# A change to a kernel

A Trainium2 kernel in Tile. Each change is traced through the code before it is run; then its result is given, and at the end why.

## The inputs

From the reference program:

~~~python
D_MODEL = 1024
BATCH = 1
SEQ = 512
DEPTH = 1
MIX_WIDTH = D_MODEL
GMLP_WIDTH = MIX_WIDTH // 2
RWKV_WIDTH = MIX_WIDTH - GMLP_WIDTH
HEAD_DIM = 64
GMLP_HEADS = GMLP_WIDTH // HEAD_DIM
RWKV_HEADS = RWKV_WIDTH // HEAD_DIM
CHUNK = 128
DECAY_LORA = 32
ICLR_LORA = 32
GATE_LORA = 96
RWKV_PROJ = 3 * RWKV_WIDTH + DECAY_LORA + ICLR_LORA + GATE_LORA
IN_WIDTH = 2 * GMLP_WIDTH + RWKV_PROJ
N_GROUPS = 4
EXPERTS_PER_GROUP = 8
N_EXPERTS = N_GROUPS * EXPERTS_PER_GROUP
TOP_K = 2
EXPERT_HIDDEN = 512
MOE_BLOCK = 128
RMS_EPS = 1e-6
LN_EPS = 1e-5
GN_EPS = 64e-5
DEPTH_2 = 2
PLE_DIM = 256
N_EVEN = (DEPTH_2 + 1) // 2
N_ODD = DEPTH_2 // 2
SSD_HEADS = 16
SSD_HEAD_DIM = 64
SSD_INNER = SSD_HEADS * SSD_HEAD_DIM
SSD_GROUPS = 2
SSD_HPG = SSD_HEADS // SSD_GROUPS
SSD_STATE = 128
SSD_CONV = 4
SSD_CHUNK = 128
SSD_XBC = SSD_INNER + 2 * SSD_GROUPS * SSD_STATE
SC_DIM = 1024
SC_CONV = 3
MIX_IN = SSD_INNER + SSD_XBC + SSD_HEADS + 3 * SC_DIM
MIX_OUT = SSD_INNER + SC_DIM
def setup_inputs(seed=0):
    out = dict(first_inputs(seed))
    for name, value in second_inputs(seed + 1).items():
        if name != "x":
            out[name + "_2"] = value
    return out
def setup_inputs(seed=0):
    import zlib
    import numpy as np
    out = dict(_drawn_inputs(seed))
    spreads = {}
    factors = {'ada_b': 4.974,
     'norm1_g': 3.462,
     'gmlp_ln_w': 7.621,
     'gmlp_ln_b': 29.05,
     'gmlp_bs': 3.46,
     'rwkv_w2': 6.962,
     'rwkv_a0': 2.727,
     'rwkv_k_k': 26.138,
     'rwkv_k_a': 5.449,
     'rwkv_gn_w': 27.071,
     'rwkv_gn_b': 46.335,
     'norm2_g': 3.524,
     'router_group_b': 8.0,
     'router_expert_b': 22.628,
     'ssd_conv_b_2': 8.0,
     'ssd_d_2': 4.399,
     'ssd_norm_w_2': 29.595,
     'b_qkv_2': 8.0,
     'attn_sinks_2': 8.0,
     'b_o_2': 5.052,
     'b_ple_gate_2': 8.0}
    for name, (base, spread) in spreads.items():
        noise = np.random.default_rng([zlib.crc32(name.encode()), seed]).standard_normal(out[name].shape)
        drawn = base * np.exp(spread * noise) if base else spread * noise
        out[name] = jnp.asarray(drawn.astype(out[name].dtype))
    for name, factor in factors.items():
        out[name] = (out[name] * factor).astype(out[name].dtype)
    return out
~~~

## The kernel

This version passes the check below. Parts that the changes do not touch are left out, as marked.

~~~python
import math
from contextlib import ExitStack
from itertools import zip_longest
import numpy as np
import concourse.bass as bass
import concourse.tile as tile
from concourse import mybir
F32 = mybir.dt.float32
F32R = mybir.dt.float32r
BF16 = mybir.dt.bfloat16
I32 = mybir.dt.int32
U32 = mybir.dt.uint32
AF = mybir.ActivationFunctionType
OP = mybir.AluOpType
AX = mybir.AxisListType
PSUM = bass.MemoryType.PSUM
T = 512
WT = 1024
D = 1024
DC = D // 128
E05 = math.exp(-0.5)
ALPHA = 4.0 ** 0.25
PV = {}
_pv_n = 0
def _pv(name, cols):
    global _pv_n
    PV[name] = (_pv_n, cols)
    _pv_n += cols
# ... lines 29 to 36 left out
NPV = _pv_n
_zr = 1024
WIN_GROUPS = [np.arange(_zr + 1536, _zr + 1664), np.arange(_zr + 1568, _zr + 1696)]
# ... lines 40 to 43 left out
WIN_HEAD = [((0, 1), range(4)), ((2, 3), range(4)), ((4,), range(8)), ((0, 1), range(4, 8)), ((2, 3), range(4, 8))]
WOUT_A = 6
def k_split(n, kk=8):
    return [min(WT // n, kk - k) for k in range(0, kk, WT // n)]
def pack_cols(w, groups):
    out = []
    for g in groups:
        k = 0
        for kt in k_split(len(g), w.shape[0] // 128):
            out.append(w[k * 128:(k + kt) * 128][:, g].reshape(kt, 128, len(g)).transpose(1, 0, 2).reshape(128, -1))
            k += kt
    return np.concatenate(out, axis=1)
CONST = {}
# ... lines 57 to 59 left out
    ph, q64 = p % 64, np.arange(64)[None, :]
# ... lines 61 to 92 left out
CONSTS = {n: _const_array(n) for n in ("c0", "c1", "c2", "c3")}
QPERM = np.concatenate([np.arange(64 * h, 64 * h + 64) for c_ in range(2) for i_ in range(4)
# ... lines 95 to 98 left out
    def pv(v):
        return np.asarray(v).reshape(-1, 128).T
# ... lines 101 to 148 left out
class Core:
    def __init__(self, tc, ctx, A):
        self.tc, self.nc, self.A, self.ctx = tc, tc.nc, A, ctx
        nc = self.nc
        pool = lambda **k: ctx.enter_context(tc.tile_pool(**k))
        self.cp = pool(name="cp", bufs=1)
        self.psx = None
        self.pvt = self.cp.tile([128, NPV], F32, name="pvt")
        nc.sync.dma_start(self.pvt, A["pv"])
        self.cst = {}
        self.const("c0", self.cp)
    def const(self, n, pool):
        self.cst[n] = pool.tile([128, CONSTS[n].shape[1]], F32, name="cst_" + n)
        self.nc.sync.dma_start(self.cst[n], self.A[n])
    def c(self, n):
        w, o, m = CONST[n]
        return self.cst[w][:, o:o + m]
    def pv(self, n, i=None):
        o, m = PV[n]
        return self.pvt[:, o:o + m] if i is None else self.pvt[:, o + i:o + i + 1]
    def open_x(self):
        self.xs = ExitStack()
        self.xp = self.xs.enter_context(self.tc.tile_pool(name="xp", bufs=1, side="right", reuse_waits="tile"))
        self.x = self.xp.tile([128, DC, T], F32, name="x")
    def close_x(self):
        self.xs.close()
    def banks(self, **n):
        if self.psx:
            self.psx.close()
        self.psx = ExitStack()
        self.ctx.push(self.psx)
        self.psp = {k: self.psx.enter_context(self.tc.tile_pool(name="ps_" + k, bufs=v, space=PSUM))
                    for k, v in n.items()}
    def weights(self, es, raw, hi, lo):
        self.raw, self.hip, self.lop = ([es.enter_context(self.tc.tile_pool(name=n, bufs=b, reuse_waits="tile"))]
                                        for n, b in (("raw", raw), ("hip", hi), ("lop", lo)))
    def mm(self):
        return self.psp["mm"].tile([128, T], F32, name="mm")
    def aux(self, tag="aux"):
        return self.psp[tag].tile([128, T], F32, name=tag)
    def wtile(self, pools, dt, name):
        return pools[0].tile([128, WT], dt, name=name)
    def load(self, src, kt, n):
        r = self.wtile(self.raw, F32, "raw")
        self.nc.sync.dma_start(r[:, :kt * n].rearrange("p (k n) -> p k n", k=kt), src)
        return r, kt, n
    def conv(self, r, kt, n):
        nc = self.nc
        m = kt * n
        hi, lo = self.wtile(self.hip, F32R, "whi"), self.wtile(self.lop, F32R, "wlo")
        nc.scalar.activation(hi[:, :m], r[:, :m], AF.Copy)
        nc.vector.tensor_tensor(lo[:, :m], r[:, :m], hi[:, :m], op=OP.subtract)
        return [(hi[:, i * n:(i + 1) * n], lo[:, i * n:(i + 1) * n]) for i in range(kt)]
    def prep(self, src, kt, n):
        return self.conv(*self.load(src, kt, n))
    def prep_cols(self, w, c0, n, k0=0, kn=None):
        kn = kn or w.shape[0] // 128
        per = WT // n
        out = []
        k = k0
        while k < k0 + kn:
            kt = min(per, k0 + kn - k)
            out += self.prep(w[k * 128:(k + kt) * 128, c0:c0 + n].rearrange("(k p) n -> p k n", p=128), kt, n)
            k += kt
        return out
    def mm3(self, ps, w, xh, xl, start, stop):
        nc = self.nc
        h, l = w
        nc.tensor.matmul(ps, h, xh, start=start, stop=False)
        nc.tensor.matmul(ps, h, xl, start=False, stop=False)
        nc.tensor.matmul(ps, l, xh, start=False, stop=stop)
    def split(self, src, xh, xl):
        self.nc.scalar.activation(xh, src, AF.Copy)
        self.nc.vector.tensor_tensor(xl, src, xh, op=OP.subtract)
    def linear(self, ws, x, evac, k_outer=False):
        n = ws[0][0].shape[1]
        nm = n // 128
        K = len(ws)
# ... lines 227 to 240 left out
    def rsqrt(self, v, r0, tmp=None):
        nc = self.nc
        nc.scalar.activation(r0, v, AF.Abs_reciprocal_sqrt)
        if tmp is None:
            nc.vector.tensor_tensor(v, v, r0, op=OP.mult)
            nc.vector.scalar_tensor_tensor(v, v, -0.5, r0, op0=OP.mult, op1=OP.mult)
        else:
            nc.scalar.activation(tmp, r0, AF.Square)
            nc.vector.scalar_tensor_tensor(v, v, -0.5, tmp, op0=OP.mult, op1=OP.mult)
        nc.vector.scalar_tensor_tensor(r0, v, 1.5, r0, op0=OP.add, op1=OP.mult)
        return r0
class Weave:
    HOP = 0.15
    def __init__(self, tc):
        self.tc = tc
        self.now, self.done, self.tasks, self.beats, self.free = 0.0, set(), [], [], dict(v=0.0, a=0.0)
    def add(self, name, gen, after=(), pace=None, lead=0.0):
        self.tasks.append(dict(name=name, gen=gen, after=set(after), ready=None, pace=pace, lead=lead))
    def beat(self, gen, start, period):
        self.beats.append([start, period, gen])
    def then(self, ops):
        at = self.now
        for op in ops.split():
            at = max(at + self.HOP, self.free[op[0]]) + float(op[1:])
            self.free[op[0]] = at
        return at + self.HOP if ops else at
    def run(self, until=None):
# ... lines 268 to 292 left out
    def end(self):
        for b in self.beats:
            for _ in b[2] or ():
                pass
def rms(K, t, xs):
    nc, c = K.nc, K.c
    ss = K.aux()
    for k in range(DC):
        sq = t(k % 2)
        nc.scalar.activation(sq, xs[k], AF.Square)
        nc.tensor.matmul(ss, c("ones"), sq, start=(k == 0), stop=(k == DC - 1))
    v = t(2)
    nc.vector.tensor_scalar(v, ss, 1.0 / D, 1e-6, op0=OP.mult, op1=OP.add)
    return K.rsqrt(v, t(3), t(0))
def first(K, dbg):
    tc, nc, A = K.tc, K.nc, K.A
    K.banks(mm=2, aux=2, inv=1, ix=1, it=1, seq=1)
    es = ExitStack()
    K.weights(es, 3, 3, 3)
    pool = lambda **k: es.enter_context(tc.tile_pool(**k))
    act = pool(name="act", bufs=8)
    er = ExitStack()
    rw = er.enter_context(tc.tile_pool(name="rw", bufs=1))
    rw2 = er.enter_context(tc.tile_pool(name="rw2", bufs=3))
    rt_ = ExitStack()
    rt = rt_.enter_context(tc.tile_pool(name="rt", bufs=2))
    t = lambda n: rt.tile([128, T], F32, name="s_" + n, bufs=2)
# ... lines 320 to 323 left out
    for h in range(2):
        for i in range(4):
            k = 4 * h + i
            xt = act.tile([128, T], F32, name="xl")
            nc.sync.dma_start(xt, A["xT"][128 * k:128 * k + 128, :])
            xin.append(xt)
    mod = K.cp.tile([128, 48], F32, name="mod")
    def ada_half(f):
        acc = rw.tile([128, 512], F32, name="acc")
# ... lines 333 to 354 left out
    def ada_steps(c0, n):
        acc = rw.tile([128, n], F32, name="acc")
# ... lines 357 to 363 left out
        ps = K.aux()
# ... lines 365 to 370 left out
    def modulate(f):
        G = K.cp.tile([128, 4], F32, name=f"nG{f}")
        nc.vector.scalar_tensor_tensor(G, mod[:, 8 + 4 * f:12 + 4 * f], 1.0, pv("norm1_g")[:, 4 * f:4 * f + 4],
                                       op0=OP.add, op1=OP.mult)
        for i in range(4):
# ... lines 376 to 378 left out
            xh = act.tile([128, T], F32R, name="xh")
            xl = act.tile([128, T], F32R, name="xl")
# ... lines 381 to 390 left out
    def win_head(i):
        return K.prep(A["w_in"][:, i * WT:(i + 1) * WT].rearrange("p (k n) -> p k n", k=8), 8, 128)
    def win(g):
        n = len(WIN_GROUPS[g])
        ws, o = [], off[g]
        for kt in k_split(n):
            ws += K.prep(A["w_in"][:, o:o + kt * n].rearrange("p (k n) -> p k n", k=kt), kt, n)
            o += kt * n
        return ws
    def wout(m):
        if m < 8:
            o = m * WOUT_A * 128
            return K.prep(A["w_out_a"][:, o:o + WOUT_A * 128].rearrange("p (k n) -> p k n", k=WOUT_A), WOUT_A, 128)
        m -= 8
        return K.prep(A["w_out_b"][m * 128:(m + 1) * 128, None, :], 1, 1024)
# ... lines 406 to 408 left out
    AHEAD = 2
    def take():
        while todo and len(made) < AHEAD + 1:
            made.append(todo.pop(0)())
        return made.pop(0)
    omm = rw.tile([128, 14], F32, name="omm")
    o = PV["mu_l0"][0]
    nc.vector.tensor_scalar(omm, pvt[:, o:o + 14], -1.0, 1.0, op0=OP.mult, op1=OP.add)
    oka = rw.tile([128, 4], F32, name="oka")
    nc.vector.tensor_scalar(oka, pv("k_a"), -1.0, 1.0, op0=OP.mult, op1=OP.add)
    def shift(ps, out, name, i):
        col = PV[name][0] + i
        nc.scalar.activation(out, ps, AF.Copy, scale=omm[:, col - o:col - o + 1])
        nc.vector.scalar_tensor_tensor(out[:, 1:], ps[:, :T - 1], pvt[:, col:col + 1], out[:, 1:],
                                       op0=OP.mult, op1=OP.add)
    wa2 = rw.tile([64, 512], F32, name="wa2")
    nc.gpsimd.dma_start(wa2, A["wa2"])
    g2 = rw.tile([128, 512], F32, name="g2")
    nc.gpsimd.memset(g2[:32], 0.0)
    nc.gpsimd.dma_start(g2[32:], A["g2"])
    lx = rw.tile([128, T], F32, name="lx")
    lg = rw.tile([128, T], F32, name="lg")
    heads = [K.mm(), K.mm(), K.aux("inv"), K.aux("ix"), K.aux("it")]
    def head(ms, f, tiles):
        for i in range(4):
            for m in ms:
                w = tiles[m][i] if m < 4 else tiles[m][4 * f + i]
                K.mm3(heads[m], w, *h[4 * f + i], start=(f + i == 0), stop=(f + i == 4))
                yield
# ... lines 438 to 440 left out
    for ms in ((0, 1), (2, 3), (4,)):
# ... lines 442 to 449 left out
    tiles = [t0[:4], t0[4:], t1[:4], t1[4:], tv]
# ... lines 451 to 456 left out
    Z = {}
    yT = {}
    keep = lambda n: rw2.tile([128, T], F32, name="q_" + n)
    for _ in head((2, 3, 4), 1, tiles):
        pass
    for m in range(3):
        Z[0, m] = rt.tile([128, T], F32, name="z_" + "rkv"[m])
        shift(heads[2 + m], Z[0, m], ("mu_r", "mu_k", "mu_v")[m], 0)
    def lin_pair(j):
        for m in range(3):
            ws = take()
            ps = K.mm()
            for k in range(8):
                K.mm3(ps, ws[k], *h[k], start=(k == 0), stop=(k == 7))
                if k < 7:
                    yield (0.64, "", "a0.95 v1.13") if k == 0 else (0.64, "")
            o = rt.tile([128, T], F32, name="z_" + "rkv"[m])
            shift(ps, o, ("mu_r", "mu_k", "mu_v")[m], j)
            Z[j, m] = o
            yield (0.64, "", "a0.57 v0.66") if m < 2 else (0.64, "a0.57 v0.66")
    c8 = lambda t: t.rearrange("p (c t) -> p c t", t=64)
    HS = (slice(0, 64), slice(64, 128))
    CC = [slice(i * 64, (i + 1) * 64) for i in range(8)]
    mb = lambda n, w=8: c(n)[:, None, :].to_broadcast([128, w, 64])
    ST = {}
    def prod(l, r, same=False, bank="aux"):
        ps = K.aux(bank)
        for cc in CC:
            for s in HS:
                nc.tensor.matmul(ps[s, cc], l[s, cc], r[s] if same else r[s, cc], start=True, stop=True)
        return ps
    def tok(src, o):
        ps = K.aux()
        for cc in CC:
            for s in HS:
                nc.tensor.matmul(ps[s, cc], src[s, cc], c("i64")[s], start=True, stop=True)
        nc.scalar.activation(o, ps, AF.Copy)
        return o
    def rwkv_a(j):
        r, k, v = Z[j, 0], Z[j, 1], Z[j, 2]
        js = slice(j * 128, (j + 1) * 128)
        ps = K.aux()
        nc.tensor.matmul(ps, wa2[:32, js], lx[:32], start=True, stop=True)
        sg = t("sg")
        nc.scalar.activation(sg, ps, AF.Sigmoid, bias=pv("w0", j))
        yield 0.43, "", "a1.85"
        ps = K.aux()
        nc.tensor.matmul(ps, wa2[32:64, js], lx[32:64], start=True, stop=True)
        a = t("a")
        nc.scalar.activation(a, ps, AF.Sigmoid, bias=pv("a0", j))
# ... lines 507 to 515 left out
        fc = rw2.tile([128, 8], F32, name="q_fc")
        nc.vector.tensor_tensor(fc[:, :7, None], c8(dm)[:, :7, 63:64], c8(cs)[:, 1:, 31:32], op=OP.add)
        nc.vector.tensor_tensor(sg, dm, sg, op=OP.subtract)
        ps = K.aux()
# ... lines 520 to 530 left out
        art = rw2.tile([128, 8, 2, 64], F32, name="q_art")
# ... lines 532 to 539 left out
        nt = rw.tile([128, T], F32, name="s_nt", bufs=2)
# ... lines 541 to 570 left out
        ps = K.aux()
        nc.tensor.matmul(ps, c("bd"), k2, start=True, stop=True)
        bon = keep("bon")
        nc.vector.tensor_tensor(bon, ps, v, op=OP.mult)
        yield 0.85, "", "v0.6"
        S = keep("S")
        nc.scalar.activation(S, prod(ktt, vt), AF.Copy)
        yield 1.28, "", "a0.5"
        U, y1 = keep("U"), rw2.tile([128, T], F32, name="q_y1", bufs=4)
        nc.scalar.activation(U, prod(aak, vt), AF.Copy)
        yield 1.28, "", "a0.5"
        nc.scalar.activation(y1, prod(vt, ark), AF.Copy)
        yield 1.28, "", "a0.5"
        ST[j].update(art=art, bon=bon, btt=btt, S=S, arb=arb, U=U, y1=y1, fc=fc)
    def part(t, sz, w):
        return t.rearrange("p (c b u s) -> p c b u s", c=8, u=2, s=sz)[:, :, :, w, :]
    def rwkv_inv(j):
        nt = ST[j]["nt"]
        X, XT = rw.tile([128, T], F32, name="s_X"), keep("XT")
        nc.vector.tensor_tensor(c8(XT), c8(nt), mb("lv1"), op=OP.mult)
        nc.vector.tensor_tensor(c8(XT), c8(XT), mb("i64"), op=OP.add)
        ps = prod(nt, c("i64"), same=True, bank="inv")
# ... lines 593 to 595 left out
        for sz in (2, 4, 8, 16, 32):
            P = rw.tile([128, T], F32, name="s_P")
# ... lines 598 to 607 left out
    def rwkv_seq(j):
        q = ST[j]
        art, btt, S, U, XT, fc = q["art"], q["btt"], q["S"], q["U"], q["XT"], q["fc"]
        for ch in range(8):
# ... lines 612 to 620 left out
            for s in HS:
                nc.tensor.matmul(ps[s, :64], XT[s, cc], U[s, cc], start=True, stop=True)
            nc.scalar.activation(U[:, cc], ps[:, :64], AF.Copy)
            yield 0.15, "a0.3"
            if ch < 7:
# ... lines 626 to 634 left out
    def rwkv_out(j):
        q = ST[j]
        art, S, U, arb = q["art"], q["S"], q["U"], q["arb"]
        js = slice(j * 128, (j + 1) * 128)
        py = K.aux()
        for ch in range(8):
# ... lines 641 to 648 left out
        nc.vector.tensor_tensor(y, py, y, op=OP.add)
        ps = K.aux()
# ... lines 651 to 653 left out
        sq = rw.tile([128, T], F32, name="o_sq")
        nc.scalar.activation(sq, y, AF.Square)
        ps = K.aux()
        nc.tensor.matmul(ps, c("bd"), sq, start=True, stop=True)
        nc.vector.tensor_scalar(sq, ps, 1.0 / 64, 64e-5, op0=OP.mult, op1=OP.add)
        ri = K.rsqrt(sq, rw.tile([128, T], F32, name="o_ri"))
# ... lines 660 to 663 left out
        ps = K.aux()
        nc.tensor.matmul(ps, g2[:, js], lg, start=True, stop=True)
        nc.vector.tensor_tensor(y, y, ps, op=OP.mult)
    vn = []
    def gmlp_v(q):
        wv = take()
        for b in range(4):
            ps = K.mm()
            bs = slice(b * 128, (b + 1) * 128)
            for k in range(8):
                xh, xl = h[k]
# ... lines 675 to 680 left out
            if q == 0:
                vn.append(rw.tile([128, 512], F32, name="vn", bufs=4))
# ... lines 683 to 686 left out
            st = rw2.tile([128, 6], F32, name="gst")
            nc.vector.bn_stats(st, v)
            ag = rw2.tile([128, 2], F32, name="gag")
            nc.vector.bn_aggr(ag, st)
            sd = rw2.tile([128, 1], F32, name="gsd")
            nc.vector.tensor_scalar(sd, ag[:, 1:2], 1e-5, None, op0=OP.add)
            rs = K.rsqrt(sd, rw2.tile([128, 1], F32, name="grs"))
            nc.vector.tensor_scalar(v, v, ag[:, 0:1], rs, op0=OP.subtract, op1=OP.mult)
    gm = []
    def gmlp_u():
# ... lines 697 to 714 left out
        for m in range(4):
            ws = take()
            ps = K.mm()
            for k in range(8):
                K.mm3(ps, ws[k], *h[k], start=(k == 0), stop=(k == 7))
                yield (0.64, "", "a0.95 v1.13") if k == 0 else (0.64, "")
            u = t("bt")
# ... lines 722 to 737 left out
    def fin(i, y):
        xh = act.tile([128, T], F32R, name="xh")
        xl = act.tile([128, T], F32R, name="xl")
        K.split(y, xh, xl)
        yT[i] = (xh, xl)
    def add_x(m, ps):
        nc.vector.scalar_tensor_tensor(K.x[:, m, :], ps, mod[:, 16 + m:17 + m], K.x[:, m, :], op0=OP.mult, op1=OP.add)
    def out_a():
        for m in range(8):
            ws = take()
            ps = K.mm()
            for k in range(WOUT_A):
                K.mm3(ps, ws[k], *yT[k], start=(k == 0), stop=(k == WOUT_A - 1))
                yield (0.64, "", "a0.95 v1.13") if k == 0 else (0.64, "")
            add_x(m, ps)
# ... lines 753 to 755 left out
        after = [DENSE[i - 1] for i in [DENSE.index(n)] if i] + dict(L2=["A0"], L3=["A1"], u=["A3"]).get(n, [])
# ... lines 757 to 768 left out
    for k in range(DC):
        nc.sync.dma_start(K.x[:, k, :], A["xT"][128 * k:128 * k + 128, :])
    w.run("O1")
    fin(4, ST[0]["y1"])
# ... lines 773 to 778 left out
    wb = [take()[0], take()[0]]
    K.banks(mm=4, aux=4)
    K.ss = K.aux()
    sqs = []
    def square():
        nc.tensor.matmul(K.ss, c("ones"), sqs[0], start=(len(done) == 0), stop=(len(done) == 7))
        done.append(sqs.pop(0))
    done = []
    for m in range(8):
        ps = K.mm()
        ms = slice(m * 128, m * 128 + 128)
        for i in range(2):
            K.mm3(ps, (wb[i][0][:, ms], wb[i][1][:, ms]), *yT[6 + i], start=(i == 0), stop=(i == 1))
        add_x(m, ps)
        if m > 1:
            square()
        sqs.append(rw.tile([128, T], F32, name="o_sq" if m % 2 else "o_ri"))
# ... lines 796 to 798 left out
    K.mod = mod
# ... lines 800 to 803 left out
DENSE = ["L1", "v0", "L2", "v1", "L3", "u"]
LEAD = dict(A=0.0, I=0.0, Q=15.5, O=16.8)
PACE = dict(L1=1.6, v0=0.91, L2=1.52, v1=3.16, L3=2.5, u=1.35, out=1.98)
BIG = 1.0e6
SLOTS = 2 * T
BLK = 96
MORE = 10
def moe(K, dbg):
    tc, nc, A = K.tc, K.nc, K.A
    c, pv, mod = K.c, K.pv, K.mod
    ET = mybir.EngineType
    K.mid = K.ctx.enter_context(tc.tile_pool(name="mid", bufs=1))
    es = ExitStack()
    K.weights(es, 6, 7, 7)
    pool = lambda **k: es.enter_context(tc.tile_pool(reuse_waits="tile", **k))
    mo = pool(name="mo", bufs=1)
    mo2 = pool(name="mo2", bufs=2)
    xsort = mo.tile([128, DC, SLOTS + BLK], F32, name="xsort")
    K.const("c2", mo)
    wg0 = []
    h2d = tc.dram_tile([T, D], F32, name="h2d")
    yd = tc.dram_tile([2 * T, D], F32, name="yd")
    rwt = mo.tile([128, DC, 36], F32, name="rwt")
    nc.gpsimd.dma_start(rwt, A["rw"].rearrange("(k p) n -> p k n", p=128))
    rbt = mo.tile([128, 1], F32, name="rbt")
    nc.gpsimd.dma_start(rbt[:36], A["rb"])
    one16, bef16 = mo.tile([128, 128], BF16, name="one16"), mo.tile([128, 128], BF16, name="bef16")
    nc.scalar.activation(one16, c("ones"), AF.Copy)
    nc.scalar.activation(bef16, c("before"), AF.Copy)
    gate0 = A["moe_gate"][0].rearrange("(p k) n -> p k n", p=128)
    def weights(name, e):
        src = A["moe_" + name][e]
        if len(src.shape) == 3:
            src = src.rearrange("o k n -> (o k) n")
        src = src.rearrange("(p k) n -> p k n", p=128)
        kt = WT // src.shape[2]
        hs = []
        for k in range(0, src.shape[1], kt):
            hs += K.prep(src[:, k:k + kt, :], kt, src.shape[2])
        return hs
    raw0 = [K.load(gate0[:, k:k + 2, :], 2, 512) for k in range(0, 8, 2)]
    er = ExitStack()
    rt = er.enter_context(tc.tile_pool(name="rt", bufs=1, reuse_waits="tile"))
    h2 = rt.tile([128, DC, T], F32, name="h2")
    ps_l = K.mm()
    v = rt.tile([128, T], F32, name="n0")
    nc.vector.tensor_scalar(v, K.ss, 1.0 / D, 1e-6, op0=OP.mult, op1=OP.add)
    r = K.rsqrt(v, rt.tile([128, T], F32, name="n1"), rt.tile([128, T], F32, name="n2"))
    G = mo.tile([128, DC], F32, name="nG")
# ... lines 853 to 858 left out
    LT = rt.tile([36, T], F32, name="LT")
    nc.scalar.activation(LT, ps_l[:36], AF.Identity, bias=rbt[:36])
    ps_l = K.mm()
    for b in range(4):
        nc.tensor.transpose(ps_l[:, b * 36:(b + 1) * 36], LT[:, b * 128:(b + 1) * 128], c("ident")[:36, :36])
    L = rt.tile([128, 4, 36], F32, name="L")
    nc.vector.tensor_copy(L.rearrange("p b n -> p (b n)"), ps_l[:, :144])
    for b in range(4):
        ht = rt.tile([128, D], F32, name="ht", bufs=2)
        for q in range(2):
            ps = K.aux()
            for i in range(4):
                nc.tensor.transpose(ps[:, i * 128:(i + 1) * 128], h2[:, 4 * q + i, b * 128:(b + 1) * 128], c("ident"))
            nc.scalar.activation(ht[:, q * 512:(q + 1) * 512], ps, AF.Copy)
        nc.sync.dma_start(h2d[b * 128:(b + 1) * 128, :], ht)
    n = [0]
    def sm(shape, dt=F32, p=None):
        n[0] += 1
        return (p or rt).tile([128] + shape, dt, name=f"r{n[0]}")
    V = nc.vector
    io = lambda name, m: c(name)[:, None, :].to_broadcast([128, 4, m])
    bc = lambda a, m: a[:, :, None].to_broadcast([128, 4, m])
    def first_max(x, m, iob):
        mx, eq, mn, oh = sm([4]), sm([4, m]), sm([4]), sm([4, m])
        V.tensor_reduce(mx, x, axis=AX.X, op=OP.max)
        V.tensor_tensor(eq, x, bc(mx, m), op=OP.is_equal)
        V.tensor_tensor(eq, eq, io(iob, m), op=OP.mult)
        V.tensor_reduce(mn, eq, axis=AX.X, op=OP.min)
        V.tensor_tensor(oh, io(iob, m), bc(mn, m), op=OP.is_equal)
        return mx, oh
# ... lines 889 to 911 left out
    E = [E2[:, 0], E2[:, 1]]
# ... lines 913 to 945 left out
    for i in range(2):
        B = sm([4, 8])
        V.tensor_tensor(B, c("io16")[:, None, :8].to_broadcast([128, 4, 8]), bc(pbf[:, i, :], 8), op=OP.is_equal)
        V.tensor_tensor(B, B, bc(c("tok"), 8), op=OP.mult)
        for b in range(4):
            R = rt.tile([128, 128], F32, name="R", bufs=3)
# ... lines 952 to 964 left out
    for i in range(2):
        for b in range(4):
            R = rt.tile([128, 128], F32, name="R", bufs=3)
            V.tensor_scalar(R[:, :BLK], c("io128")[:, :BLK], rank[:, i, b:b + 1], None, op0=OP.is_equal)
            B = rt.tile([128, 64], F32, name="B2", bufs=3)
# ... lines 970 to 972 left out
    def rows_of(ps, m, mk):
        f, yi, w = mk("f", [m]), mk("yi", [m], I32), mk("w", [m])
        f, yi, w, ps = f[:BLK], yi[:BLK], w[:BLK], ps[:BLK]
        V.tensor_scalar(f, ps[:, :m], 0.5, BIG, op0=OP.is_lt, op1=OP.mult)
        V.tensor_tensor(f, f, ps[:, :m], op=OP.add)
        V.tensor_scalar(yi, f, -1.0, None, op0=OP.add)
        V.tensor_copy(w, ps[:, m:2 * m])
        return yi, w
# ... lines 981 to 984 left out
    x0 = [mo.tile([128, DC, BLK], F32R, name=n_) for n_ in ("x0h", "x0l")]
    for s in range(8):
        xg = h2.rearrange("p k t -> p (k t)")[:, s % 4 * D:s % 4 * D + D]
        nc.gpsimd.indirect_dma_start(out=xg, out_offset=None, in_=h2d,
                                     in_offset=bass.IndirectOffsetOnAxis(ap=tki[:, s:s + 1], axis=0))
        xv = xg.rearrange("p (f k) -> p k f", k=8)
        for q in range(2):
            ps = K.aux()
            for i in range(4):
                nc.tensor.transpose(ps[:, i * 128:(i + 1) * 128], xv[:, 4 * q + i, :], c("ident"))
            o = xsort[:, 4 * q:4 * q + 4, s * 128:(s + 1) * 128]
            ps = ps.rearrange("p (k t) -> p k t", k=4)
            if s == 0:
                K.split(ps[:, :, :BLK], x0[0][:, 4 * q:4 * q + 4, :], x0[1][:, 4 * q:4 * q + 4, :])
            (nc.scalar.copy if q else V.tensor_copy)(o, ps)
    K.ple = tc.dram_tile([2, D, T], F32, name="ple")
    for i in range(2):
        p = rt.tile([128, 2, T], F32, name="p")
        nc.sync.dma_start(p, A["pT"][i].rearrange("(k p) t -> p k t", p=128))
        ph, pl = rt.tile([128, 2, T], F32R, name="ph"), rt.tile([128, 2, T], F32R, name="pl")
        K.split(p, ph, pl)
        wp = [K.prep(A["w_ple"][i][k * 128:(k + 1) * 128, None, :], 1, D)[0] for k in range(2)]
        for m in range(8):
            ms = slice(m * 128, m * 128 + 128)
            ps = K.mm()
            for k in range(2):
                K.mm3(ps, (wp[k][0][:, ms], wp[k][1][:, ms]), ph[:, k, :], pl[:, k, :], start=(k == 0), stop=(k == 1))
            o = rt.tile([128, T], F32, name="po", bufs=2)
            nc.scalar.activation(o, ps, AF.Copy)
            nc.sync.dma_start(K.ple[i, ms, :], o)
    nx, qe, qs = sm([32], p=mo), sm([32], p=mo), sm([32], p=mo)
    V.tensor_scalar(nx, cnt, BLK + 0.5, None, op0=OP.is_gt)
    for lim in range(2 * BLK, T, BLK):
        V.scalar_tensor_tensor(nx, cnt, lim + 0.5, nx, op0=OP.is_gt, op1=OP.add)
    V.tensor_tensor_scan(qe, nx, zero32, 0.0, op0=OP.add, op1=OP.add)
    V.tensor_tensor(qs, qe, nx, op=OP.subtract)
    nxi = sm([1], I32, p=mo)
    V.tensor_copy(nxi, qe[:, 31:32])
    E32 = [sm([4, 32], p=mo) for _ in range(2)]
    for i in range(2):
        nc.gpsimd.tensor_copy(E32[i], E[i])
    E = E32
    er.close()
    wk = pool(name="wk", bufs=2)
    def lin(ps, xh, xl, ww, n0=0):
        for k in range(len(ww)):
            wh, wl = ww[k]
            wh, wl = wh[:, n0:n0 + 512], wl[:, n0:n0 + 512]
            nc.tensor.matmul(ps, xh[:, k, :], wh, start=(k == 0), stop=False)
            nc.tensor.matmul(ps, xl[:, k, :], wh, start=False, stop=False)
            nc.tensor.matmul(ps, xh[:, k, :], wl, start=False, stop=(k == len(ww) - 1))
    def gated(e, start, wg=None):
        if start is None:
            xh, xl = x0
        else:
            xh = wk.tile([128, DC, BLK], F32R, name="exh")
            xl = wk.tile([128, DC, BLK], F32R, name="exl")
            K.split(xsort[:, :, bass.ds(start, BLK)], xh, xl)
        pg, pu = K.mm()[:BLK], K.mm()[:BLK]
        lin(pg, xh, xl, wg or weights("gate", e))
        g = wk.tile([BLK, 512], F32, name="eg")
# ... lines 1046 to 1049 left out
    def turned(g):
        gv = g.rearrange("p (f k) -> p k f", k=4)
        pt = K.aux()
        for k in range(4):
            nc.tensor.transpose(pt[:, k * BLK:(k + 1) * BLK], gv[:, k, :], c("ident")[:BLK, :BLK])
        hh = wk.tile([128, 4, BLK], F32R, name="ehh")
        hl = wk.tile([128, 4, BLK], F32R, name="ehl")
        K.split(pt[:, :4 * BLK].rearrange("p (k t) -> p k t", k=4), hh, hl)
        return hh, hl
    def down(e, hh, hl, yi, w):
        wd = weights("down", e)
        y = wk.tile([BLK, D], F32, name="ey")
        for q in range(2):
            pd = K.aux()[:BLK]
            lin(pd, hh, hl, wd, q * 512)
            nc.scalar.activation(y[:, q * 512:(q + 1) * 512], pd, AF.Copy, scale=w)
        nc.gpsimd.indirect_dma_start(out=yd, out_offset=bass.IndirectOffsetOnAxis(ap=yi, axis=0),
                                     in_=y, in_offset=None, bounds_check=2 * T - 1, oob_is_err=False)
    def overflow(total):
        eo = ExitStack()
        ov = eo.enter_context(tc.tile_pool(name="ov", bufs=1))
        om = lambda n, shape, dt=F32: ov.tile([128] + shape, dt, name="o_" + n)
        ge, lt_, t8 = om("ge", [16, 32]), om("lt", [16, 32]), om("t8", [16, 32])
        q3 = c("io16")[:, :, None].to_broadcast([128, 16, 32])
        b3 = lambda t: t[:, None, :].to_broadcast([128, 16, 32])
        V.tensor_tensor(ge, q3, b3(qe), op=OP.is_ge)
        eqf, stf = om("eqf", [16]), om("stf", [16])
        V.tensor_reduce(eqf, ge, axis=AX.X, op=OP.add)
        V.tensor_scalar(eqf, eqf, 31.0, None, op0=OP.min)
        V.tensor_tensor(lt_, q3, b3(qs), op=OP.is_ge)
        V.tensor_tensor(ge, lt_, ge, op=OP.subtract)
        V.tensor_tensor(t8, q3, b3(qs), op=OP.subtract)
        V.tensor_scalar(t8, t8, 1.0, float(BLK), op0=OP.add, op1=OP.mult)
        V.tensor_tensor(t8, t8, b3(st), op=OP.add)
        V.tensor_tensor(t8, t8, ge, op=OP.mult)
        V.tensor_reduce(stf, t8, axis=AX.X, op=OP.add)
        eqi, sqi = om("eqi", [16], I32), om("sqi", [16], I32)
        V.tensor_copy(eqi, eqf)
        V.tensor_copy(sqi, stf)
        qt, pl_ = om("qt", [2, 4]), om("pl", [2, 4])
        blk, tmp = om("blk", [2, 4]), om("tmp", [4, 32])
        V.tensor_scalar(blk, rank, BLK - 0.5, None, op0=OP.is_gt)
        for lim in range(2 * BLK, T, BLK):
            V.scalar_tensor_tensor(blk, rank, lim - 0.5, blk, op0=OP.is_gt, op1=OP.add)
        V.scalar_tensor_tensor(pl_, blk, -float(BLK), rank, op0=OP.mult, op1=OP.add)
        for i in range(2):
            V.tensor_tensor(tmp, E[i], qs[:, None, :].to_broadcast([128, 4, 32]), op=OP.mult)
            V.tensor_reduce(qt[:, i, :], tmp, axis=AX.X, op=OP.add)
        V.tensor_tensor(qt, qt, blk, op=OP.add)
        V.tensor_scalar(blk, blk, 0.5, None, op0=OP.is_gt)
        V.tensor_tensor(qt, qt, blk, op=OP.mult)
        V.tensor_scalar(qt, qt, -1.0, None, op0=OP.add)
        ps = K.aux()
        for i in range(2):
            for b in range(4):
                R, B = om("R", [BLK]), om("B", [32])
                V.tensor_scalar(R, c("io128")[:, :BLK], pl_[:, i, b:b + 1], None, op0=OP.is_equal)
                V.tensor_scalar(B[:, :16], c("io16"), qt[:, i, b:b + 1], yrow[:, i, b:b + 1], op0=OP.is_equal, op1=OP.mult)
                V.tensor_scalar(B[:, 16:], c("io16"), qt[:, i, b:b + 1], wtk[:, i, b:b + 1], op0=OP.is_equal, op1=OP.mult)
                nc.tensor.matmul(ps[:BLK, :32], R, B, start=(i == 0 and b == 0), stop=(i == 1 and b == 3))
        yq, wq = rows_of(ps, 16, om)
        with tc.For_i(0, total, 1) as q:
            why = "blocks and experts are counted on the chip"
            e = nc.values_load(eqi[0:1, bass.ds(q, 1)], engines=(ET.SP,), min_val=0, max_val=31,
                               skip_runtime_bounds_check_because=why)
            start = nc.values_load(sqi[0:1, bass.ds(q, 1)], engines=(ET.Activation, ET.DVE), min_val=0, max_val=SLOTS,
                                   skip_runtime_bounds_check_because=why)
            y1, w1 = om("y1", [1], I32), om("w1", [1])
            y1, w1 = y1[:BLK], w1[:BLK]
            V.tensor_copy(y1, yq[:, bass.ds(q, 1)])
            V.tensor_copy(w1, wq[:, bass.ds(q, 1)])
            e = bass.ds(e, 1)
            down(e, *turned(gated(e, start)), y1, w1)
        eo.close()
    hid = None
    for e in range(32):
        start = None
        if e:
            start = nc.values_load(sti[0:1, e:e + 1], engines=(ET.Activation, ET.DVE), min_val=0, max_val=SLOTS,
                                   skip_runtime_bounds_check_because="the starts are sums of the experts' counts")
        g = gated(e, start, None if e else wg0)
        if e:
            down(e - 1, *hid, yi[:, e - 1:e], ws[:, e - 1:e])
        hid = turned(g)
    down(31, *hid, yi[:, 31:], ws[:, 31:])
    total = nc.values_load(nxi[0:1, 0:1], min_val=0, max_val=MORE,
                           skip_runtime_bounds_check_because="no more blocks lie beyond the experts' first")
    with tc.If(total > 0):
        overflow(total)
    rooms = xsort.rearrange("p k s -> p (k s)")
    ys = []
    for b in range(4):
        for i in range(2):
            o = (2 * b + i) * D
            ys.append(rooms[:, o:o + D])
            nc.sync.dma_start(ys[-1], yd[i * T + b * 128:i * T + (b + 1) * 128, :])
    ss = K.mm()
    K.r = K.xp.tile([128, T], F32, name="r3")
    for b in range(4):
        y0, y1 = ys[2 * b:2 * b + 2]
        bs = slice(b * 128, (b + 1) * 128)
        V.tensor_tensor(y0, y0, y1, op=OP.add)
        for q in range(2):
# ... lines 1153 to 1155 left out
                                    c("ident"))
            for i in range(4):
                k = 4 * q + i
                V.scalar_tensor_tensor(K.x[:, k, bs], ps[:, i * 128:(i + 1) * 128], mod[:, 40 + k:41 + k],
                                       K.x[:, k, bs], op0=OP.mult, op1=OP.add)
            sq = wk.tile([128, 4, 128], F32, name="eg")
            nc.scalar.activation(sq, K.x[:, 4 * q:4 * q + 4, bs], AF.Square)
            for i in range(4):
                nc.tensor.matmul(ss[:, bs], c("ones"), sq[:, i, :], start=(q == 0 and i == 0), stop=(q == 1 and i == 3))
        v = wk.tile([128, 128], F32, name="cv")
        V.tensor_scalar(v, ss[:, bs], 1.0 / D, 1e-6, op0=OP.mult, op1=OP.add)
        K.rsqrt(v, K.r[:, bs])
    es.close()
HALVES = (slice(0, T // 2), slice(T // 2, T))
class LayerNorm:
    def __init__(self, K, t):
        self.K, self.t = K, t
        self.s, self.q = t("s"), t("q")
        self.n = [0, 0]
    def add(self, x, half=None):
        nc = self.K.nc
        sl = slice(0, T) if half is None else HALVES[half]
        hs = (0, 1) if half is None else (half,)
        if self.n[hs[0]] == 0:
            nc.scalar.activation(self.s[:, sl], x[:, sl], AF.Copy)
            nc.scalar.activation(self.q[:, sl], x[:, sl], AF.Square)
        else:
# ... lines 1183 to 1188 left out
    def finish(self, half):
        K, nc = self.K, self.K.nc
# ... lines 1191 to 1194 left out
        m, v = self.s[:, sl], self.q[:, sl]
        nc.scalar.activation(m, p1[:, sl], AF.Copy, scale=1.0 / D)
        sq = self.t("sq")[:, sl]
        nc.scalar.activation(sq, p1[:, sl], AF.Square, scale=1.0 / D)
# ... lines 1199 to 1201 left out
    def apply(self, x, half, g, b, xh, xl):
        nc = self.K.nc
        sl = HALVES[half]
        x, xh, xl = x[:, sl], xh[:, sl], xl[:, sl]
        nc.vector.tensor_tensor(x, x, self.m, op=OP.subtract)
        nc.vector.tensor_tensor(x, x, self.r, op=OP.mult)
        nc.vector.tensor_scalar(x, x, g, b, op0=OP.mult, op1=OP.add)
        self.K.split(x, xh, xl)
def second(K, out, dbg=None):
    tc, nc, A = K.tc, K.nc, K.A
# ... lines 1212 to 1214 left out
    rows = K.mid.tile([128, 304], F32, name="rows2")
# ... lines 1216 to 1219 left out
    act = es.enter_context(tc.tile_pool(name="act", bufs=16, reuse_waits="tile"))
    pair = lambda: (act.tile([128, T], F32R, name="xh"), act.tile([128, T], F32R, name="xl"))
    eb = ExitStack()
    fp = eb.enter_context(tc.tile_pool(name="fn", bufs=1, reuse_waits="tile"))
    xs_ = chunks()
    x3 = []
    for k in range(DC):
        V.scalar_tensor_tensor(xs_[k], xs_[k], pv("final_g", k), K.r, op0=OP.mult, op1=OP.mult)
        xh, xl = pair()
        K.split(xs_[k], xh, xl)
        x3.append((xh, xl))
    xd = tc.dram_tile([D, T], F32, name="xd")
    for k in range(DC):
        nc.scalar.dma_start(xd[k * 128:(k + 1) * 128, :], xs_[k])
# ... lines 1234 to 1236 left out
    sp = eb.enter_context(tc.tile_pool(name="ssd", bufs=1, reuse_waits="tile"))
    sp2 = eb.enter_context(tc.tile_pool(name="ssd2", bufs=2, reuse_waits="tile"))
    t1 = lambda n, m=T: sp.tile([128, m], F32, name="s_" + n)
    t2 = lambda n, m=T: sp2.tile([128, m], F32, name="s2_" + n)
    def group(c0, n=256):
        return K.prep_cols(A["w_mix"], c0, n)
    xf, Bf, Cf = [None] * 8, [None] * 2, [None] * 2
    def ev_conv(m):
        def ev(i, ps):
            j = m + i
            o = sp.tile([128, T], F32, name=f"s_xbc{j}")
# ... lines 1248 to 1264 left out
    wdh, wdl = sp.tile([128, 128], F32R, name="wdh"), sp.tile([128, 128], F32R, name="wdl")
    K.split(wdr, wdh, wdl)
    ps = K.mm()
    for k in range(DC):
        ks = slice(k * 16, k * 16 + 16)
        K.mm3(ps[:16], (wdh[:, ks], wdl[:, ks]), *x3[k], start=(k == 0), stop=(k == DC - 1))
    dtT = t1("ar")
    nc.scalar.activation(dtT[:16], ps[:16], AF.Copy)
    ps = K.mm()
    for b in range(4):
        nc.tensor.transpose(ps[:, b * 16:(b + 1) * 16], dtT[:16, b * 128:(b + 1) * 128], c("ident")[:16, :16])
    u = sp.tile([128, 4, 16], F32, name="d_u")
    V.tensor_tensor(u, ps[:, :64].rearrange("p (b h) -> p b h", b=4), dtb[:, None, :].to_broadcast([128, 4, 16]), op=OP.add)
    sm = lambda n: sp.tile([128, 4, 16], F32, name="d_" + n)
# ... lines 1279 to 1298 left out
    ps = K.aux()
# ... lines 1300 to 1302 left out
    ps = K.aux()
# ... lines 1304 to 1309 left out
    ps = K.aux()
    nc.tensor.matmul(ps[:64, :128], fl(da), c("su"), start=True, stop=True)
    ar = t1("ar2", 128)
    V.tensor_copy(ar[:64], ps[:64, :128])
    ard = tc.dram_tile([64, 128], F32, name="ard")
    nc.gpsimd.dma_start(ard, ar[:64])
    for m in range(0, 8, 2):
        K.linear(group(1024 + m * 128), x3, ev_conv(m))
    ysc = []
    def short(i0):
        wb, wc, wh = (group(2560 + o + i0 * 128) for o in (0, 1024, 2048))
        for i in range(2):
# ... lines 1322 to 1325 left out
            a = t1("sc")
            nc.scalar.activation(a, pp["c"], AF.Copy)
            K.linear(cut(wh), x3, lambda m, ps: pp.update(h=ps))
            V.tensor_tensor(a, pp["h"], a, op=OP.mult)
            o = t1("so")
            nc.scalar.activation(o, a, AF.Copy, scale=pv("sc2", j))
            for d in (1, 2):
                V.scalar_tensor_tensor(o[:, d:], a[:, :T - d], pv(f"sc{2 - d}", j), o[:, d:], op0=OP.mult, op1=OP.add)
            K.linear(cut(wb), x3, lambda m, ps: pp.update(b=ps))
            V.tensor_tensor(o, pp["b"], o, op=OP.mult)
            xh, xl = pair()
            K.split(o, xh, xl)
            ysc.append((xh, xl))
    state = {}
    def ssd(b, g):
        bs = slice(b * 128, (b + 1) * 128)
        hs = slice(g * 8, g * 8 + 8)
        px = K.aux()
        for i in range(4):
# ... lines 1345 to 1349 left out
        ps = K.aux()
# ... lines 1351 to 1353 left out
        row = sp.tile([128, 8, 128], F32, name="s2_row")
        nc.scalar.dma_start(row, bass.AP(tensor=ard.tensor, offset=ard.offset + (b * 16 + g * 8) * 128,
                                         ap=[[0, 128], [128, 8], [1, 128]]))
        M = sp.tile([128, 8, 128], F32, name="s2_M")
# ... lines 1358 to 1365 left out
        py = K.aux()
# ... lines 1367 to 1395 left out
    for g in range(2):
        acc = {}
        def ev(i, ps, m0):
            m = m0 + i
            sg = t2("cv")
            nc.scalar.activation(sg, ps, AF.Silu)
            V.tensor_tensor(xf[m], xf[m], sg, op=OP.mult)
            sq = t2("cv")
            nc.scalar.activation(sq, xf[m], AF.Square)
            if "a" not in acc:
                acc["a"] = t1("v")
                V.tensor_copy(acc["a"], sq)
            else:
                V.tensor_tensor(acc["a"], acc["a"], sq, op=OP.add)
# ... lines 1410 to 1412 left out
        ps = K.aux()
# ... lines 1414 to 1417 left out
        for m in range(4 * g, 4 * g + 4):
            V.scalar_tensor_tensor(xf[m], xf[m], pv("ssd_g", m), r, op0=OP.mult, op1=OP.mult)
            ysd[m] = pair()
            K.split(xf[m], *ysd[m])
    eb.close()
    K.open_x()
    for k in range(DC):
        nc.scalar.dma_start(K.x[:, k, :], xd[k * 128:(k + 1) * 128, :])
    lp = es.enter_context(tc.tile_pool(name="lp", bufs=1, reuse_waits="tile"))
    lp2 = es.enter_context(tc.tile_pool(name="lp2", bufs=2, reuse_waits="tile"))
    lt = lambda n: lp.tile([128, T], F32, name="l_" + n)
    lt2 = lambda n: lp2.tile([128, T], F32, name="l2_" + n)
    def cols(ws, m):
        return [(a[:, m * 128:(m + 1) * 128], b[:, m * 128:(m + 1) * 128]) for a, b in ws]
    def residual(ws, ys, m0, ln=None, scale=ALPHA, bias=None, k_outer=False):
        K.linear(ws, ys, lambda i, ps: add_to(m0 + i, ps, None, ln, scale, bias), k_outer)
    def add_to(m, ps, half, ln, scale, bias):
        sl = slice(0, T) if half is None else HALVES[half]
        x, ps = K.x[:, m, sl], ps[:, sl]
        if bias is not None:
            nc.scalar.activation(x, x, AF.Identity, scale=scale, bias=pv(bias, m))
            V.tensor_tensor(x, x, ps, op=OP.add)
        elif scale == 1.0:
            V.tensor_tensor(x, x, ps, op=OP.add)
        else:
            V.scalar_tensor_tensor(x, x, scale, ps, op0=OP.mult, op1=OP.add)
        if ln:
            ln.add(K.x[:, m, :], half)
    def residual_norm(wss, ys, m0, ln, g, b, i, scale=ALPHA, bias=None):
        ws = [cols(w, j) for w in wss for j in range(2)]
        xs = [pair() for _ in range(DC)]
        for half, hs in enumerate(HALVES):
            for j, w in enumerate(ws):
                ps = K.mm()
                for k in range(len(w)):
                    K.mm3(ps[:, hs], w[k], ys[k][0][:, hs], ys[k][1][:, hs], start=(k == 0), stop=(k == len(w) - 1))
                add_to(m0 + j, ps, half, ln, scale, bias)
            ln.finish(half)
# ... lines 1456 to 1458 left out
    def linear_halves(ws, xs):
        ps = [K.mm() for _ in ws]
        for hs in HALVES:
            for k in range(DC):
                for p, w in zip(ps, ws):
                    K.mm3(p[:, hs], w[k], xs[k][0][:, hs], xs[k][1][:, hs], start=(k == 0), stop=(k == DC - 1))
        return ps
    def ffn_ple(i, xs, last):
        wg, wu, wd = A["w_ffn_gate"][i], A["w_ffn_up"][i], A["w_ffn_down"][i]
        ln = LayerNorm(K, lt)
        for p0, pn in ((0, 8), (8, 8), (16, 6)):
            hid = []
            for m in range(p0, p0 + pn, 2):
                tg, tu = K.prep_cols(wg, m * 128, 256), K.prep_cols(wu, m * 128, 256)
                pp = {}
                def ev(j, ps):
                    pp[j] = ps
                def fin(j):
                    sg, h = lt2("sg"), lt2("h")
                    nc.scalar.activation(sg, pp["g", j], AF.Silu)
                    V.tensor_tensor(h, sg, pp["u", j], op=OP.mult)
                    hid.append(pair())
                    K.split(h, *hid[-1])
                if m == 0:
                    for (t, j), ps in zip(((t, j) for j in range(2) for t in "gu"),
# ... lines 1484 to 1499 left out
        def ev(m, ps):
            pl = lt2("h")
            nc.sync.dma_start(pl, K.ple[i, m * 128:(m + 1) * 128, :])
            g = lt2("sg")
            nc.scalar.activation(g, ps, AF.Sigmoid, bias=pv("b_pg", i * 8 + m))
            V.tensor_tensor(g, g, pl, op=OP.mult)
            x = K.x[:, m, :]
            V.tensor_tensor(x, x, g, op=OP.add)
            if last:
                nc.sync.dma_start(out[m * 128:(m + 1) * 128, :], x)
            else:
                new.append(pair())
                K.split(x, *new[-1])
        for m, ps in enumerate(linear_halves([cols(w, j) for w in (gate(0), gate(1)) for j in range(2)], xs)):
            ev(m, ps)
# ... lines 1515 to 1524 left out
    ap = eq.enter_context(tc.tile_pool(name="at", bufs=1, reuse_waits="tile"))
    ap2 = eq.enter_context(tc.tile_pool(name="at2", bufs=2, reuse_waits="tile"))
    K.const("c3", ap)
    K.banks(mm=2, sc=2, pt=2, po=2)
    q = ap.tile([128, DC, T], F32, name="q")
    kk = ap.tile([128, 2, T], F32, name="kk")
    vv = ap.tile([128, 4, 256], F32, name="vv")
# ... lines 1532 to 1534 left out
    for b in range(4):
        ps = K.mm()
        bs = slice(b * 128, (b + 1) * 128)
        for k in range(DC):
            xh, xl = xs[k]
# ... lines 1540 to 1545 left out
    def attend(kc, b):
        bs = slice(b * 128, (b + 1) * 128)
        nb = 2 if b else 1
        n = nb * 128
        k0 = (b - (nb - 1)) * 128
        po = K.aux("po")
        for s in range(2):
            hs = slice(s * 64, s * 64 + 64)
            for i0 in (0, 2):
                h0 = kc * 8 + s * 4 + i0
# ... lines 1556 to 1559 left out
                P = lt2("sg").rearrange("p (i n) -> p i n", i=2)
                m = ap2.tile([128, 2], F32, name="pm")
# ... lines 1562 to 1565 left out
                nm, es_, sm_ = (ap2.tile([128, 2], F32, name=n_) for n_ in ("pn", "pe", "ps"))
# ... lines 1567 to 1581 left out
                PT = lt2("h")
                if nb == 2:
                    nc.scalar.activation(PT, pt, AF.Copy)
                else:
                    v2 = lambda t: t.rearrange("p (i k q) -> p i k q", i=2, k=2)[:, :, 0, :]
                    nc.scalar.activation(v2(PT), v2(pt), AF.Copy)
                for i in range(2):
                    for kb in range(nb):
                        o = (i * 2 + kb) * 128
                        nc.tensor.matmul(po[hs, (i0 + i) * 128:(i0 + i + 1) * 128],
                                         vv[:, b - (nb - 1) + kb, (2 * kc + s) * 64:(2 * kc + s + 1) * 64],
                                         PT[:, o:o + 128], start=(kb == 0), stop=(kb == nb - 1))
        V.tensor_copy(q[:, kc * 4:kc * 4 + 4, bs], po.rearrange("p (i q) -> p i q", i=4))
    def queries(kc):
        for g in range(2):
            m0 = kc * 4 + 2 * g
            K.linear(K.prep_cols(A["w_qkv"], m0 * 128, 256), xs,
                     lambda m, ps: nc.scalar.activation(q[:, m0 + m, :], ps, AF.Identity, bias=pv("b_q", m0 + m)))
    os_ = []
    def attended(kc):
        for b in range(4):
            attend(kc, b)
        for m in range(4 * kc, 4 * kc + 4):
            os_.append(pair())
            K.split(q[:, m, :], *os_[-1])
    queries(0)
    attended(0)
# ... lines 1609 to 1612 left out
    K.banks(mm=4, aux=4)
# ... lines 1614 to 1620 left out
def model(tc, A, out):
    with ExitStack() as ctx:
        K = Core(tc, ctx, A)
        first(K, None)
        moe(K, None)
        second(K, out)
def kernel(**inputs):
# ... lines 1628 to 1630 left out
    arrays, A = {}, {}
    for name, a in lay_out(inputs).items():
        arrays[f"in_{name}_dram"] = a
        A[name] = nc.dram_tensor(f"in_{name}_dram", a.shape, mybir.dt.from_np(a.dtype), kind="ExternalInput").ap()
    out = nc.dram_tensor("out_0_dram", (D, T), F32, kind="ExternalOutput").ap()
# ... lines 1636 to 1640 left out
~~~

## The check

Each version is built for the chip and then run in the instruction-level simulator with its race detector on. The run must end, and the outputs must be finite and agree with the reference within bounds. A version can fail by a data race, a semaphore race, a deadlock, NaN or inf, wrong values, a read of memory that it has not written, or a refusal by the build. The simulator fills memory that was never written with NaN and refuses most reads of bytes that still belong to an earlier tile. Tile gives a tile its slot at its first write; tiles of one tag take their slots in the order in which the code first writes them, while other ready work may be reordered; a deadlock over slots is found when the kernel is built.

## Change 1, to the kernel above

~~~diff
--- before.py
+++ after.py
@@ -997,21 +997,6 @@
             if s == 0:
                 K.split(ps[:, :, :BLK], x0[0][:, 4 * q:4 * q + 4, :], x0[1][:, 4 * q:4 * q + 4, :])
             (nc.scalar.copy if q else V.tensor_copy)(o, ps)
-    K.ple = tc.dram_tile([2, D, T], F32, name="ple")
-    for i in range(2):
-        p = rt.tile([128, 2, T], F32, name="p")
-        nc.sync.dma_start(p, A["pT"][i].rearrange("(k p) t -> p k t", p=128))
-        ph, pl = rt.tile([128, 2, T], F32R, name="ph"), rt.tile([128, 2, T], F32R, name="pl")
-        K.split(p, ph, pl)
-        wp = [K.prep(A["w_ple"][i][k * 128:(k + 1) * 128, None, :], 1, D)[0] for k in range(2)]
-        for m in range(8):
-            ms = slice(m * 128, m * 128 + 128)
-            ps = K.mm()
-            for k in range(2):
-                K.mm3(ps, (wp[k][0][:, ms], wp[k][1][:, ms]), ph[:, k, :], pl[:, k, :], start=(k == 0), stop=(k == 1))
-            o = rt.tile([128, T], F32, name="po", bufs=2)
-            nc.scalar.activation(o, ps, AF.Copy)
-            nc.sync.dma_start(K.ple[i, ms, :], o)
     nx, qe, qs = sm([32], p=mo), sm([32], p=mo), sm([32], p=mo)
     V.tensor_scalar(nx, cnt, BLK + 0.5, None, op0=OP.is_gt)
     for lim in range(2 * BLK, T, BLK):
@@ -1026,6 +1011,7 @@
     E = E32
     er.close()
     wk = pool(name="wk", bufs=2)
+    pl = pool(name="pl", bufs=1)
     def lin(ps, xh, xl, ww, n0=0):
         for k in range(len(ww)):
             wh, wl = ww[k]
@@ -1132,6 +1118,24 @@
             down(e - 1, *hid, yi[:, e - 1:e], ws[:, e - 1:e])
         hid = turned(g)
     down(31, *hid, yi[:, 31:], ws[:, 31:])
+    K.ple = tc.dram_tile([2, D, T], F32, name="ple")
+    def ple_parts(i):
+        p = pl.tile([128, 2, T], F32, name="p")
+        nc.sync.dma_start(p, A["pT"][i].rearrange("(k p) t -> p k t", p=128))
+        ph, pl_ = pl.tile([128, 2, T], F32R, name="ph"), pl.tile([128, 2, T], F32R, name="pl")
+        K.split(p, ph, pl_)
+        return ph, pl_, [K.prep(A["w_ple"][i][k * 128:(k + 1) * 128, None, :], 1, D)[0] for k in range(2)]
+    def ple(i, ph, pl_, wp):
+        for m in range(8):
+            ms = slice(m * 128, m * 128 + 128)
+            ps = K.mm()
+            for k in range(2):
+                K.mm3(ps, (wp[k][0][:, ms], wp[k][1][:, ms]), ph[:, k, :], pl_[:, k, :], start=(k == 0), stop=(k == 1))
+            o = pl.tile([128, T], F32, name="po", bufs=2)
+            nc.scalar.activation(o, ps, AF.Copy)
+            nc.sync.dma_start(K.ple[i, ms, :], o)
+    ple(0, *ple_parts(0))
+    parts1 = ple_parts(1)
     total = nc.values_load(nxi[0:1, 0:1], min_val=0, max_val=MORE,
                            skip_runtime_bounds_check_because="no more blocks lie beyond the experts' first")
     with tc.If(total > 0):
@@ -1165,6 +1169,7 @@
         v = wk.tile([128, 128], F32, name="cv")
         V.tensor_scalar(v, ss[:, bs], 1.0 / D, 1e-6, op0=OP.mult, op1=OP.add)
         K.rsqrt(v, K.r[:, bs])
+    ple(1, *parts1)
     es.close()
 HALVES = (slice(0, T // 2), slice(T // 2, T))
 class LayerNorm:
~~~

### Trace

1. The diff, hunk by hunk.
 - Hunk 1 removes the PLE block from the `rt` phase: DRAM tile `ple`, `rt` tags `p`, `ph`, `pl`, `po`, four `K.prep` calls and sixteen `K.mm()` tiles.
 - Hunk 2 opens `pl = pool(name="pl", bufs=1)` after `wk`.
 - Hunk 3 creates `K.ple` after `down(31, ...)`, defines `ple_parts` and `ple`, runs `ple(0, *ple_parts(0))` and then `parts1 = ple_parts(1)`, all before the `tc.If`.
 - Hunk 4 adds `ple(1, *parts1)` after the last `K.rsqrt(v, K.r[:, bs])` and before `es.close()`.

2. Names. `ple_parts` reads `pl` from the enclosing `moe`, where it is now the pool. Its own local is `pl_`, so `pl.tile(...)` never meets a tile in place of the pool. In `ple` the parameter `pl_` holds the low part and `pl.tile` is again the pool. `overflow` assigns its own local `pl_`, which does not leak. `ple` the function and `K.ple` the attribute are distinct. `p`, `o`, `ps` and `m` are local to the new functions, so no value that `moe` needs, such as `yi`, `ws` or `total`, is overwritten.

3. Who writes `K.ple` before it is read? The only printed reader is in `ffn_ple`: `nc.sync.dma_start(pl, K.ple[i, m * 128:(m + 1) * 128, :])`. `ple(0)` writes rows 0..1023 of plane 0 in eight pieces (m=0: 0..127, m=3: 384..511, m=7: 896..1023), and `ple(1)` does the same for plane 1. Both calls are unconditional and stand outside the `tc.If`. `second` runs after `moe`, so both planes are written earlier in the code. The dependency goes through a tracked DRAM tile, which gives the reader a wait on the writer's completion. That wait is what the Trainium skill's DMA page requires when one DMA reads what another wrote.

4. The single-buffer tags of `pl`. `p` is [128,2,512] F32, 4096 B. `ple_parts(0)` fills `p`, and the split writes `ph` and `pl`. `ple(0)` reads them in 8 × 2 `mm3` calls. `ple_parts(1)` then needs slot 0 of each tag again. The last reader of the first `p` is its split, and the last reader of the first `ph`/`pl` is the m=7 matmul. All of these come before the second writes in the code, and none needs anything from call 1. `po` has two slots: m=0 takes one, m=1 the other, and m=2 waits for the store of m=0. At `ple(1)` m=0 waits for a store of `ple(0)`. Every such wait points backwards.

5. Weight slots across the branch. `parts1` holds two `whi` and two `wlo` tiles from before the `If` until `ple(1)` after it. `hip` and `lop` have 7 slots each, so 5 remain for the loop in `overflow`. Its body takes `gated`, which is gate (shape[2]=512, kt=2, 8/2 = 4 tiles). A further weight load is probably in the left-out lines of `gated`. Then `down` takes kt=1, 4 tiles.
 - First trip: gate takes 4 of 5, and `lin(pg, ...)` reads all four and frees them. At most one later tile is made ahead, and the rest wait for gate matmuls that need nothing later. Down's 4 fit likewise.
 - Middle and last trips start with the same 5 free slots.
 - `raw` is fully free, because `conv` has read both `parts1` raws. `raw` holds nothing across the branch.

6. Would step 5 break if slots were handed out strictly in turn? Then the sixth new `whi` would land on a `parts1` tile, whose release lies beyond the `If`, and that would be a deadlock. Tile takes slots from a free pool at first write. The printed code has a consistent pattern: `act` in `second` has 16 `xh` slots, and `ffn_ple` calls `pair()` for 8, 8 and 6 hidden tiles through three rounds while the eight `xs` pairs feed the gate and up matmuls. Strict turns would put the second round on the live `xs`. The free-pool rule is what closes the suspicion: five slots suffice for any group of four.

7. Is holding `parts1` over a branch that may not run a hazard? The writes (`K.split(p, ph, pl_)` and the two `conv` calls) precede the `If` unconditionally. The reads follow it, and nothing in `overflow` touches the `pl` pool. Whether `total` is 0 or 10, the bytes are the same.

8. PSUM. `moe` prints only `K.mm()` and `K.aux()`, under `K.banks(mm=4, aux=4)` of `first`, eight banks. `ple(0)` uses `mm` one bank at a time, and each is freed by `nc.scalar.activation(o, ps, AF.Copy)`. `pg` and `pu` in a loop trip need two. At the tail `ss = K.mm()` keeps one of the four until the last `tensor_scalar` on it, and `ple(1)` comes afterwards. For the groups, `start=(k == 0)` on the first matmul of `mm3` clears the bits of its own bank. The PSUM page's danger, two open groups in one bank, does not arise because every `ps` has its own bank. The left-out lines 1153 to 1155 evidently make a `ps` for the tail transposes; they precede `ple(1)` too.

9. Operands. F32R weights of 128 columns with F32R moving operands of 512 columns write [128,512] F32, exactly one 2 KiB bank. `K.split` on [128,2,512] has equal shapes, one ScalarE copy and one VectorE subtract, all starting at partition 0. The DMAs are SBUF to or from DRAM without casts. These instructions are the removed ones verbatim, apart from the pool they draw on.

10. Space. `rt` loses 3 × 4096 + 2 × 2048 = 16384 B, and the later phase gains the same 16384 B.
 - Printed `wk` tags: exh 3072, exl 3072, eg 2048, ehh 1536, ehl 1536, ey 4096, cv 512 = 15872, times 2 = 31744 B, plus whatever `gated` hides (one 2 KiB tag would add 4096).
 - `ov`: 3 × 2048 + 512 + 384 and small ones, under 8 KiB.
 - New later peak: about 31744 + 16384 + 8000 = 56 KB, or 60 KB with a hidden tag.
 - The old `rt` peak, which fitted: h2 16384, n0..n2 6144, LT 2048, L 576, ht 8192, R 1536, B2 768, PLE tiles 16384 = 52032 B, plus all the `sm` tiles of routing.

 The two peaks are close and neither full total can be formed, since the constants and `gated` are partly left out. Some risk of a refusal stays, with no printed line showing one.

11. Pool nesting and closing. `wk`, then `pl`, then `ov` open in stack order. `eo.close()` drops `ov` first, and `es.close()` comes after `ple(1)`. Every new tile is therefore last used before its pool closes. The output stores from `po` are tracked readers, so pools opened in `second` over those bytes wait for them.

12. Neighbours of the moved work. `E32` and `er.close()` no longer follow the PLE writes, but neither used their results. `xsort` is reused as `rooms` up to 8 × 1024 = 8192 of 8960 elements, and PLE does not touch it. `yd` is read by the sync queue after `parts1`'s loads on that queue. Its order against the indirect scatters still comes from tracked dependencies on `yd`, not from queue order.

13. Weighing. No schedule-certain fault appears. The riskiest new access is the read of `parts1`'s weight tiles by `ple(1)` across the overflow branch. It is closed by the 7 slots of `K.weights(es, 6, 7, 7)` under free-pool allocation, with groups of four in the loop. Behind it ranks a build refusal over space or over slots in the loop, possible but unproved. The forecast is that the version passes.

Verdict before the run: it passes the check (chance of passing: 77 in 100).

### Result

The version deadlocked.

~~~text
DeadlockException: Deadlock detected!
Tile whi_10770 (needed by I-10642, BassTileConditionalBlock from kernel.py::1141) is waiting for a slot of tag 'whi' (without tag= or offset=, a tile's tag is its name) of pool 'hip' (bufs=7); only 2 of that tag's slots are held (by whi_10625, whi_10631), but this control-flow block can't start until as many are free as its body uses.
If the tiles on a line above must be live at the same time, raise bufs= for their tag or give some of them another tag.
  line 1641, in kernel: with tile.TileContext(nc) as tc:
~~~

## Trying a fix

The conditional block of `with tc.If(total > 0):` is waiting for `whi` slots in pool `hip` (bufs=7), while `whi_10625` and `whi_10631` hold two. The change placed `parts1 = ple_parts(1)` before the branch, and its two `K.prep` calls make two `whi` tiles that `ple(1, *parts1)` reads only after it. The printed body alone uses four gate tiles and four down tiles. The block cannot start on five free slots, although its tiles could take turns once inside, and the two holders are freed only behind it: a cycle. `wlo` is in the same position. A repair must leave no weight tile live across the branch. Making `parts1` just after the branch frees both tags at once and needs no extra memory; raising `bufs` would have to cover the whole body's demand.

~~~diff
--- before.py
+++ after.py
@@ -1136,9 +1136,9 @@
             nc.sync.dma_start(K.ple[i, ms, :], o)
     ple(0, *ple_parts(0))
-    parts1 = ple_parts(1)
     total = nc.values_load(nxi[0:1, 0:1], min_val=0, max_val=MORE,
                            skip_runtime_bounds_check_because="no more blocks lie beyond the experts' first")
     with tc.If(total > 0):
         overflow(total)
+    parts1 = ple_parts(1)
     rooms = xsort.rearrange("p k s -> p (k s)")
     ys = []
~~~

The matmuls of `ple(0)` release their two `whi` and two `wlo` tiles before the branch, so all seven slots of each tag can become free. After it, `parts1` takes two slots and nothing else in `moe` asks for any before `ple(1)`. The tiles of `pl` keep their backward waits, and the arithmetic is unchanged. The main remaining risk is space: `pl` adds 16384 bytes beside `wk` and `ov`, and the full total rests on lines left out. Chance of passing: 86 in 100.

The patched version passed the check.

The run confirms that with no PLE weight tile live across the branch the version builds and passes; it was not run on a chip. The patch cures the fault: the program no longer holds those slots at the block's entry. It gives up loading and splitting part 1's data ahead of the branch, while both PLE parts stay at the end of `moe`. The run does not show how many slots the block demands. The try's "A repair must leave no weight tile live across the branch" is too strict: the message also offers a larger `bufs=`, which was not run.

## Why change 1 failed

A control-flow block starts only when as many slots of a tag are free as its body uses for tiles first written in it; the rule is the message's own. Before the change every PLE weight tile had its last reader in the `rt` phase, ahead of the branch, so no PLE tile was held at its entry. How Tile counts a body's use is not printed; the message shows that five slots were too few.

On a chip. The build stops while the instructions are being ordered, so no program exists and nothing reaches a chip.

The trace in hindsight. Step 5 went wrong. It saw the right place, "`parts1` holds two `whi` and two `wlo` tiles from before the `If`", and counted five free slots correctly, then let the body recycle them group by group: "`lin(pg, ...)` reads all four and frees them". That assumed the branch may start with fewer slots than its body uses. Tile schedules an `If` as a discrete unit whose instructions cannot be interleaved with those outside. With `K.weights(es, 6, 7, 7)` and at least eight `whi` written in the body, that should have raised the question of the demand at entry; the precise rule comes from the message.

Step 6 tested only strict rotation against a free pool, and its conclusion "five slots suffice for any group of four" does not settle when a block may start. Step 7 checked the bytes across the branch and not the slots. Step 13 named the right risk and closed it with the same false argument, so its "No schedule-certain fault appears" was wrong too. Step 10's space worry did not come true: the patched version keeps the same `pl` pool and passes.

To carry over. When a tile is written before a control-flow block such as `tc.If` and read after it, compare the slots left of its tag with all the slots the block's body uses for tiles first written in it, since Tile wants them free before the block starts and not one group at a time.
